# A change to a kernel

A Trainium2 kernel in raw Bass. Each change is traced through the code before it is run; then its result is given, and at the end why.

## The inputs

From the reference program:

~~~python
D_MODEL = 1024
BATCH = 1
SEQ = 512
DEPTH = 2
DEC_BATCH = 1
DEC_SEQ = 32
PAST_LEN = 512
CHUNK = 64
Q_BLOCK = 128
HEAD_DIM = 64
FOX_HEADS = 8
DIFF_HEADS = 4
RWKV_HEADS = 8
FOX_W = FOX_HEADS * HEAD_DIM
DIFF_W = DIFF_HEADS * 2 * HEAD_DIM
RWKV_W = RWKV_HEADS * HEAD_DIM
BRANCH_W = 512
N_BRANCH = 3
DECAY_LORA = 64
AAA_LORA = 64
GATE_LORA = 128
RWKV_IN = 3 * RWKV_W + DECAY_LORA + AAA_LORA + GATE_LORA
ROT_DIM = HEAD_DIM // 4
ROPE_THETA = 500000.0
N_MEM = 256
XATTN_HEADS = 4
XATTN_HEAD_DIM = 128
XATTN_W = XATTN_HEADS * XATTN_HEAD_DIM
FFN_HIDDEN = -(-8 * D_MODEL // (3 * 256)) * 256
IN_SPLITS = (FOX_W, FOX_W, FOX_W, FOX_HEADS, DIFF_W, DIFF_W, DIFF_W, RWKV_IN, N_BRANCH * D_MODEL)
IN_WIDTH = sum(IN_SPLITS)
RWKV_SPLITS = (RWKV_W, RWKV_W, RWKV_W, DECAY_LORA, AAA_LORA, GATE_LORA)
FORGET_BIAS_MEAN = 2.0
RMS_EPS = 1e-6
RWKV_GN_EPS = 64e-5
kernel_name = 'hybrid_fox_diff_rwkv7_stream_step'
~~~

The reference program's inputs, by name, type and shape:

~~~text
x_prompt: float32 [1, 512, 1024]
x_sample: float32 [1, 32, 1024]
mem_prompt: float32 [1, 256, 1024]
cache_fox_k: float32 [2, 1, 512, 8, 64]
cache_fox_v: float32 [2, 1, 512, 8, 64]
cache_fox_logf: float32 [2, 1, 512, 8]
cache_diff_k: float32 [2, 1, 512, 4, 2, 64]
cache_diff_v: float32 [2, 1, 512, 4, 128]
state_rwkv: float32 [2, 1, 8, 64, 64]
state_rwkv_shift: float32 [2, 1, 1792]
cache_mem_k: float32 [2, 1, 256, 4, 128]
cache_mem_v: float32 [2, 1, 256, 4, 128]
norm_mix_pre: float32 [2, 1024]
norm_mix_post: float32 [2, 1024]
w_in: float32 [2, 1024, 7944]
fox_forget_bias: float32 [2, 8]
diff_lambda: float32 [2, 4, 64]
diff_subln: float32 [2, 128]
rwkv_mu: float32 [2, 1792]
rwkv_w0: float32 [2, 512]
rwkv_w2: float32 [2, 64, 512]
rwkv_a0: float32 [2, 512]
rwkv_a2: float32 [2, 64, 512]
rwkv_g2: float32 [2, 128, 512]
rwkv_kk_scale: float32 [2, 512]
rwkv_ka: float32 [2, 512]
rwkv_rk: float32 [2, 8, 64]
rwkv_ln_gain: float32 [2, 512]
rwkv_ln_bias: float32 [2, 512]
w_branch: float32 [2, 3, 512, 1024]
w_out: float32 [2, 1024, 1024]
norm_x_pre: float32 [2, 1024]
norm_x_post: float32 [2, 1024]
norm_mem: float32 [2, 1024]
w_xq: float32 [2, 1024, 512]
w_xkv: float32 [2, 1024, 1024]
w_xo: float32 [2, 512, 1024]
norm_ffn_pre: float32 [2, 1024]
norm_ffn_post: float32 [2, 1024]
w_ffn_in: float32 [2, 1024, 5632]
w_ffn_out: float32 [2, 2816, 1024]
~~~

## The kernel

This version passes the check below. Parts that the changes do not touch are left out, as marked.

~~~python
from contextlib import ExitStack
import math
import numpy as np
import concourse.bass as bass
from concourse import mybir
F32 = mybir.dt.float32
BF16 = mybir.dt.bfloat16
F32R = mybir.dt.float32r
ACT = mybir.ActivationFunctionType
ALU = mybir.AluOpType
AX = mybir.AxisListType
ds = bass.ds
D_MODEL, SEQ, DEPTH, DEC_SEQ, PAST = 1024, 512, 2, 32, 512
# ... lines 14 to 81 left out
def constants():
# ... lines 83 to 104 left out
    lam = [0.8 - 0.6 * math.exp(-0.3 * l) for l in range(DEPTH)]
# ... lines 106 to 116 left out
def build_program(nc, A, C_const, C_rope, O):
# ... lines 118 to 122 left out
    with ExitStack() as ctx:
# ... lines 124 to 332 left out
        def half(t, h):
            return t[:, h * HT:(h + 1) * HT]
        def mid(ap, n):
            return ap.rearrange("p (a n) -> p a n", a=1)
        block = ctx.enter_context(nc.Block())
        @block.sync
        def _(sp):
            sp.dma_start(const("ident"), C_const[:, 0:P]).then_inc(ident_loaded, 16)
            for c in range(2):
                sp.dma_start(xtok[:, 0:4, c * 512:(c + 1) * 512],
                             A["x_prompt"][:, :, c * 512:(c + 1) * 512].rearrange("b (t p) d -> p (b t) d", p=P)) \
                    .then_inc((x_loaded, far_half)[c], 16)
                if c == 0:
# ... lines 346 to 352 stand in the diff
                    pos = n[0] % RING
                    n[0] += 1
                    sp.wait_ge(*last_use[pos])
                    last_use[pos] = use
                    if branch is not None:
                        src = A[name][ds(l, 1), branch:branch + 1].rearrange("l i (k p) n -> p (l i k) n", p=P)
                    else:
                        src = A[name][ds(l, 1)].rearrange("l (k p) n -> p (l k) n", p=P)
                    sp.dma_start(ring[:, pos, 0:kn, 0:width],
                                 src[:, row:row + kn, col:col + width]).then_inc(slot_loaded[pos], 16)
                load = sp.dma_start
                def after_phase(k):
# ... lines 365 to 371 stand in the diff
                            settle(sp)
                        sp.wait_ge(lf_stored, (l + 1) * 64)
                        settle(sp)
                        sp.wait_ge(fx_rows, l * 2 + min(it, 1) + 1)
                        settle(sp)
                        for h in range(2):
                            b, s = it % 2, fx_loaded[it % 2][h]
                            rows = lambda r: proj_d[it * P + r + 64 * h:it * P + r + 64 * h + 64, :]
                            hd = lambda name: A[name][ds(l, 1), :, :, it * 2 + h, :] \
                                .rearrange("l b (t p) d -> p (l b t) d", p=P)
                            sp.wait_ge(fx_free[h], g + 1)
                            load(FVR[b][0:64, h, :], rows(R_FV)).then_inc(s, 16)
                            load(FK[b][0:64, h, 0:T], rows(R_FK)).then_inc(s, 16)
                            load(FPK[b][:, h, :, :], hd("cache_fox_k")).then_inc(s, 16)
                            load(FQ[b][0:64, h, :], rows(R_FQ)).then_inc(s, 16)
                            load(FQ[b][64:65, h, :], dcum_d[0, it * 2 + h:it * 2 + h + 1, 0:T]).then_inc(s, 16)
# ... lines 388 to 394 stand in the diff
                        for i in range(2):
                            sp.wait_ge(late_stored[2 * n % 4 + i], 16 * (l * (N_LATE // 2) + n // 2 + 1))
                            settle(sp)
                        sp.wait_ge(df_free[h], g + 1)
                        load(DQ[h], rows(R_DQ)).then_inc(s, 16)
                        load(DK[h][:, 0:T], rows(R_DK)).then_inc(s, 16)
                        load(DVR[h], rows(R_DV)).then_inc(s, 16)
                        load(DPK[h], A["cache_diff_k"][ds(l, 1), :, :, ds(it * 2 + h, 1), :, :]
                             .rearrange("l b (t p) h c d -> p (l b t h) (c d)", p=P)).then_inc(s, 16)
                        load(DVT[h][:, 5:9, :], A["cache_diff_v"][ds(l, 1), :, :, ds(it * 2 + h, 1), :]
                             .rearrange("l b (t p) h d -> p (l b t h) d", p=P)).then_inc(s, 16)
                    fox_loads(0)
                    for q in (2, 3):
# ... lines 408 to 527 left out
        def _(pe):
# ... lines 529 to 597 left out
            def dense_first(l, g, v, rhs, need, sums=None):
                pe.wait_ge(split_done, l * SPLITS + v + 1 + 2)
                freed(l, g + 1)
                for k0 in range(0, KM, 2):
                    pe.wait_ge(x_split, l * X_SPLITS + need + k0 // 2 + 1)
                    for j in range(2):
                        for k in (k0, k0 + 1):
                            whi, wlo = (w[:, (v + j) % 2, k, :] for w in (WHI, WLO))
                            xhi, xlo = rhs(k)
                            for n, (w, x) in enumerate(((whi, xhi), (whi, xlo), (wlo, xhi))):
                                for h in range(2):
                                    ins = mm(PS[:, 2 * j + h, 0:HT], w, half(x, h), start=(k == 0 and n == 0),
                                             stop=(k == KM - 1 and n == 2))
                        if k == KM - 1:
                            ins.then_inc(tile_done, 1)
                    if sums is not None:
                        for a in (k0, k0 + 1):
# ... lines 615 to 621 stand in the diff
                tr(PS[:, 4, 0:NVEC], VR[0:NVEC, :], ident[0:NVEC, 0:NVEC]).then_inc(vec_turned, 1)
                norm_sums(l, 0)
                phase_end(pe, l, 0)
                def of_h_split(k):
                    return HH[:, k, :], hTR[:, k, :]
                dense_first(l, G_IN, 0, of_h_split, 0)
                for v in range(2, N_IN):
                    dense_split(l, G_IN + v, IN_PAIR[v], v, of_h_split, exact=(v == FORGET_AT), rot=IN_ROT[v])
                    if v == FORGET_AT + 1:
                        pe.wait_ge(tile_freed_dve, l * TILES + G_IN + FORGET_AT + 5)
                        pe.wait_ge(plf_loaded, 16 * (l + 1))
                        for b in range(4):
                            ins = tr(PS[0:8, 6, b * P:(b + 1) * P], PLF[:, b, :], ident)
# ... lines 635 to 645 left out
                        if h == 0:
                            pe.wait_ge(split_done, l * SPLITS + v + 2)
                        pe.wait_ge(late_evac, l * 2 * N_LATE + 2 * n + h + 1)
                    for k in range(k0, k0 + 4):
                        xhi, xlo = of_h_split(k)
                        whi, wlo = (w[:, v % 2, k, :] for w in (WHI, WLO))
                        for i, (w, x) in enumerate(((whi, xhi), (whi, xlo), (wlo, xhi))):
                            ins = mm(PS[:, 7, 0:HT], w, half(x, h), start=(k == 0 and i == 0), stop=(k == 7 and i == 2))
                    if k0 == 4:
                        ins.then_inc(late_done, 1)
                pe.wait_ge(lf_put, l + 1)
                late(0)
                pe.wait_ge(tile_freed_act, l * TILES + G_IN + N_IN + 4)
# ... lines 659 to 665 stand in the diff
                        job[0] += 1
                        pe.wait_ge(fx_put, g * 16 + j + 1)
                        settle(pe)
                        return PS[:, 4 + j % 2, :]
                    def fox_prologue(h):
                        pe.wait_ge(fx_loaded[it % 2][h], (l * 2 + it // 2 + 1) * 16 * 7)
                        b = put_bank()
                        for t in range(5):
                            w = P if t < 4 else DEC_SEQ
                            ins = tr(b[0:w, t * 64:(t + 1) * 64], FVR[it % 2][0:64, h, t * P:t * P + w], ident[0:64, 0:64])
                        ins.then_inc(fx_turned, 1)
                        b = put_bank()
                        for t in range(5):
# ... lines 679 to 738 left out
                    for k in range(13):
                        if k == 0:
                            fox_prologue(0)
                        if k == 4:
                            fox_prologue(1)
                        if k < 10 and k != 8:
                            fox_scores(k)
                        if k < (12 if it else 11):
                            late(12 * it + k + (0 if it else 1))
                        if k == 8:
                            fox_scores(k)
                        if 2 <= k <= 11:
                            jobs_of.append(job[0])
                            fox_turn(k - 2)
# ... lines 753 to 759 stand in the diff
                            late(s0)
                        pe.wait_ge(df_loaded[h], (g + 1) * 16 * 5)
                        for i, src in enumerate((DQ[h], DK[h])):
                            if i == 0 and (it, h) != (0, 0):
                                pe.wait_ge(df_rs, g * 2 + h)
                                settle(pe)
                            if i == 1:
                                pe.wait_ge(df_evac, g * 2 + h + 1)
                                settle(pe)
                            r = 2 * i if (it, h) == (0, 0) else 2 - 2 * i
                            for s in range(2):
                                ins = mm(PS[:, r + s, 0:HT], const("rot"), half(src, s), start=True,
                                         stop=True)
# ... lines 773 to 888 left out
                for p in range(4):
                    c = slice(p * P, (p + 1) * P)
                    for i, (w, x) in enumerate(((LW2[0:64, c], LXS[0:64, 0, :]), (LW2[64:128, c], LXS[64:128, 0, :]),
                                                (LG2[:, c], LXS[:, 1, :]))):
                        j = 3 * p + i
                        if j >= 3:
                            pe.wait_ge(lo_evac_act, l * 12 + j - 2)
                        for s in range(2):
                            ins = mm(PS[:, 2 * (j % 3) + s, 0:HT], w, half(x, s), start=True, stop=True)
                        ins.then_inc(lo_done, 1)
                    if p < 3:
                        both(1 + p)
                for q in (4, 5):
# ... lines 902 to 908 stand in the diff
                                ins = mm(PS[:, 2 + 2 * s, 0:hp], const("bdones"), src[:, s * hp:(s + 1) * hp], start=True,
                                         stop=True)
                            return ins
                        q0 = 6 + 4 * p
                        both(q0, it)
                        gate(q0 + 1, 0, it=it)
                        pe.wait_ge(rw_in, g * 2 + 1)
                        sums(W_RAW[:, 0, :]).then_inc(rw_sum, 1)
                        gate(q0 + 1, 1, it=it)
                        pe.wait_ge(rw_in, g * 2 + 2)
                        sums(W_RAW[:, 2, :]).then_inc(rw_sum, 1)
                        both(q0 + 2, it)
                        def three(gr, bank, at, step, pairs):
# ... lines 922 to 1133 left out
                    if k >= 3:
                        x_values(k - 3)
                pe.wait_ge(xa_evac, l * 4 + 4)
                for n in range(N_XO):
                    dense(l, G_XO + n, n % 3, U_XO + n, 4, lambda k, h: half(OX[:, k, :], h), rot=3)
                norm_added(l, 3)
                def ffn_in(it, n0, n_tiles):
                    for n in range(n0, n0 + n_tiles):
                        dense_split(l, G_FFI + n, n % 4, V_FFI + n, of_f, it=it, per=8)
                def of_f(k):
                    return HF[:, k, :], hTR[:, k, :]
                dense_first(l, G_FFI, V_FFI, of_f, 10, sums=4)
                ffn_in(0, 2, 1)
# ... lines 1147 to 1153 stand in the diff
                    for part, kn in enumerate(FFO_SPLIT):
                        dense_split(l, G_FFO + n, n % 3, V_FFO + 3 * n + part,
                                    lambda k, k0=k0: (GH[:, k0 + k, :], GL[:, k0 + k, :]), first=(part == 0),
                                    last=(part == 2), rot=3, ready=(g_ready, l * KF + k0) if n == 0 else None)
                        k0 += kn
                norm_added(l, 5)
                settle(pe)
            for c in range(2):
                pe.wait_ge(x_updated, DEPTH * 24 + 4 * c + 4)
                for b in range(5):
                    w = P if b < 4 else DEC_SEQ
                    j = 5 * c + b
                    if j >= 8:
# ... lines 1167 to 1171 left out
        def _(act):
# ... lines 1173 to 1191 left out
                f(SQ[:, a, :], xT[:, a, :], ACT.Square).then_inc(sq_act, 1)
            def norm_rstd(l, k, to=RS):
                act.wait_ge(sums_done, l * 6 + k + 1)
                for h in range(2):
                    f(half(RS, h), PS[:, SUM_OF[k] + h, 0:HT], ACT.Ln, scale=1.0 / D_MODEL, bias=eps[:, 0:1])
                act.drain()
                f(to, RS, ACT.Exp, scale=-0.5)
                act.drain().then_inc(rstd_ready, 1)
            def put_squared(l, k, g, n):
                tile(l, g + n)
                for h in range(2):
                    copy(half(hT[:, n, :], h), PS[:, 2 * (n % 3) + h, 0:HT])
                act.drain().then_inc(tile_freed_act, 1)
# ... lines 1205 to 1211 stand in the diff
                for a in range(KM):
                    norm_square(l, 0, a)
                norm_rstd(l, 0)
                phase_end(act, l, 0)
                act.wait_ge(lam_step, l * 2 + 1)
                f(small[:, 14:16], small[:, 12:14], ACT.Exp)
                act.drain().then_inc(lam_step, 1)
                e = 0
                for v, j in enumerate(IN_ORDER):
                    if j is None:
                        act.drain().then_inc(tile_freed_act, 1)
                        act.wait_ge(lf_step, l * 3 + 1)
                        f(TZ[0:8, 1, :], TZ[0:8, 0, :], ACT.Abs)
# ... lines 1225 to 1228 left out
                        act.drain().then_inc(lf_step, 1)
                        continue
                    act.wait_ge(est_free, l * 12 + e + 1)
                    tile(l, G_IN + v)
                    copy(half(EST[:, e % 4, :], 0), PS[:, 2 * IN_PAIR[v], 0:HT]).then_inc(tile_freed_act, 1)
                    e += 1
                    if v == FORGET_AT + 4:
                        act.wait_ge(lf_turned, 2 * l + 2)
                        copy(LFT[:, 0:4, :].rearrange("p a b -> p (a b)"), PS[:, 7, 0:32])
                        copy(LFT[0:DEC_SEQ, 4, :], PS[0:DEC_SEQ, 7, 32:40])
                        act.drain().then_inc(lf_put, 1)
                def late_put(q):
                    act.wait_ge(late_free, l * 2 * N_LATE + q + 1)
# ... lines 1242 to 1248 stand in the diff
                        job[0] += 1
                        act.wait_ge(fx_turned, g * 16 + j + 1)
                        return PS[:, 4 + j % 2, :]
                    def fox_prologue(h):
                        for to in (FVT, FKT):
                            b = next_job()
                            copy(to[it % 2][:, h, 0:4, :].rearrange("p a b -> p (a b)"), b[:, 0:256])
                            copy(to[it % 2][0:DEC_SEQ, h, 4, :], b[0:DEC_SEQ, 256:320])
                            act.drain().then_inc(fx_put, 1)
                        b = next_job()
                        copy(FK[it % 2][0:64, h, T:T + PAST], b[0:64, :]).then_inc(fx_put, 1)
                    def fox_exp(k):
                        i = FOX_TILES[k][1]
# ... lines 1262 to 1271 left out
                        else:
                            copy(FPT[:, k % 2, 0:P], b[:, 0:P])
                            copy(FPT[0:32, k % 2, P:P + 32], b[0:32, P:P + 32])
                            act.drain().then_inc(fx_put, 1)
                    for k in range(12):
                        if k == 0:
                            fox_prologue(0)
                        if k == 4:
                            fox_prologue(1)
                        if k < 10:
                            fox_exp(k)
                        if k % 2 == (1 if it else 0):
                            late_put(6 * it + k // 2)
# ... lines 1285 to 1291 stand in the diff
                        act.wait_ge(df_turned, g * 18 + 9 * h + 2)
                        copy(DK[h][:, T:T + PAST], PS[:, 5, :]).then_inc(df_put, 1)
                        q0 = 24 + 7 * (2 * it + h)
                        late_put(q0)
                        act.wait_ge(df_turned, g * 18 + 9 * h + 3)
                        copy(DKT[h][:, 0:4, :].rearrange("p a b -> p (a b)"), PS[:, 4, :]).then_inc(df_put, 1)
                        act.wait_ge(df_turned, g * 18 + 9 * h + 4)
                        copy(DVT[h][0:32, 4, :], PS[0:32, 5, 0:P])
                        copy(DKT[h][0:32, 4, :], PS[0:32, 5, P:2 * P])
                        act.drain().then_inc(df_put, 1)
                        late_put(q0 + 1)
                        for k in range(7):
                            if k < 5:
# ... lines 1305 to 1361 left out
                            src, to = PS[:, 2 * (j % 3) + s, 0:HT], half(LO[:, 4 * i + p, :], s)
                            if i == 0:
                                f(to, src, ACT.Sigmoid, bias=vec("rwkv_w0", p))
                            elif i == 1:
                                f(to, src, ACT.Sigmoid, bias=vec("rwkv_a0", p))
                            else:
                                copy(to, src)
                        act.drain().then_inc(lo_evac_act, 1)
                    if p < 3:
                        gate_evac(1 + p)
                exps_and_logs()
                for q in (4, 5):
                    gate_evac(q)
# ... lines 1375 to 1381 stand in the diff
                        f(RTMP[:, 2, :], RTMP[:, 0, :], ACT.Exp)
                        f(RTMP[:, 3, :], RTMP[:, 0, :], ACT.Exp, scale=-1.0)
                        f(RTMP[:, 1, :], RTMP[:, 1, :], ACT.Exp)
                        gate_evac(q0, it)
                        gate_cast(q0 + 2, it)
                        act.wait_ge(rw_clip, g * 2 + 2)
                        f(KX, KX, ACT.Ln)
                        act.drain()
                        f(KX, KX, ACT.Exp, scale=-0.5, bias=eps[:, 2:3])
                        act.drain().then_inc(rw_exps, 1)
                        for n in (1, 2):
                            gate_evac(q0 + n, it)
                            gate_cast(q0 + n + 2, it)
# ... lines 1395 to 1515 left out
                norm_rstd(l, 3)
                for a in range(0, KM, 2):
                    for b in (a, a + 1):
                        act.wait_ge(x_updated, l * 24 + 16 + b + 1)
                        settle(act)
                        f(HF[:, b, :], xT[:, b, :], ACT.Copy, scale=vec("norm_ffn_pre", b)).then_inc(h_ready, 1)
                    for b in (a, a + 1):
                        norm_square(l, 4, b)
                norm_rstd(l, 4, RSF)
                def sigmoids(it, s0, n_slots):
                    for s in range(s0, s0 + n_slots, 2):
                        for m in range(2):
                            n = 2 * s + m
# ... lines 1529 to 1535 stand in the diff
                for n in range(N_FFO):
                    put_squared(l, 5, G_FFO, n)
                norm_rstd(l, 5)
            for c in range(2):
                for b in range(0, 5, c + 1):
                    w = P if b < 4 else DEC_SEQ
                    act.wait_ge(end_turned, 5 * c + b + 1)
                    copy(otok[0:w, b, c * 512:(c + 1) * 512], PS[0:w, (5 * c + b) % 8, :]).then_inc(end_put, 1)
        @block.vector
        def _(dve):
            tt, ts, stt, copy = dve.tensor_tensor, dve.tensor_scalar, dve.scalar_tensor_tensor, dve.tensor_copy
            dve.memset(ones[:, :], 1.0)
            dve.memset(eps[:, 0:1], RMS_EPS)
# ... lines 1549 to 1601 left out
                copy(hi, src)
            def split_unit(l, v, it=0, per=0, depth=None):
                n, kn = unit_of(v), depth or depth_of(v)
                hi, lo, w = (x.rearrange("p k n -> p (k n)")
                             for x in (WHI[:, v % 2, 0:kn, :], WLO[:, v % 2, 0:kn, :], ring[:, n % RING, 0:kn, :]))
                dve.wait_ge(slot_loaded[n % RING], 16 * (l * USES[n % RING] + n // RING + 1 + it * (per // RING)))
                take_high(hi, w)
                dve.drain()
                tt(lo, w, hi.bitcast(F32), ALU.subtract)
                dve.drain().then_inc(split_done, 1)
            def split_x(src, hi, lo, tiles):
                for a in range(0, tiles, 2):
                    hi_a, lo_a, src_a = (x[:, a:a + 2, :].rearrange("p a n -> p (a n)") for x in (hi, lo, src))
# ... lines 1615 to 1621 stand in the diff
                split_unit(l, 1)
                phase_end(dve, l, 0)
                prenorm_split(l, 0, "norm_mix_pre", HH)
                dve.wait_ge(vec_loaded, (l + 1) * 16 * 19)
                tt(lamp[:, :, :], lam4[:, 0:4:2, :], lam4[:, 1:4:2, :], ALU.mult)
                dve.drain()
                dve.tensor_reduce(small[:, 12:14], lamp[:, :, :], AX.X, ALU.add)
                dve.drain().then_inc(lam_step, 1)
                dve.wait_ge(lam_step, l * 2 + 2)
                c0 = _c["lam"][0]
                tt(small[:, 16:17], small[:, 15:16], small[:, 14:15], ALU.subtract)
                dve.drain()
                tt(small[:, 16:17], small[:, 16:17], CB[:, ds(l + c0, 1)], ALU.subtract)
# ... lines 1635 to 1661 left out
                        copy(LFX[0:8, 0:T], AF[0:8, :])
                        dve.drain()
                        dve.tensor_tensor_scan(DC[0:8, 0:SEQ], ones_row[:, 0:SEQ], LFX[0:8, 0:SEQ], 0.0, ALU.mult, ALU.add)
                    if v == FORGET_AT + 3:
                        dve.tensor_tensor_scan(DC[0:8, T:T + PAST], ones_row[:, 0:PAST], LFX[0:8, T:T + PAST], 0.0,
                                               ALU.mult, ALU.add)
                        dve.drain()
                        dve.tensor_tensor_scan(DC[0:8, SEQ:T], ones_row[:, 0:DEC_SEQ], LFX[0:8, SEQ:T],
                                               DC[0:8, T + PAST - 1:T + PAST], ALU.mult, ALU.add)
                        dve.drain()
                        ts(NDC[0:8, :], DC[0:8, :], -1.0, None, ALU.mult)
                        dve.drain().then_inc(dc_ready, 1)
                def late_split(n):
# ... lines 1675 to 1681 stand in the diff
                        dve.wait_ge(fx_scores, g * 10 + k + 1)
                        dve.tensor_reduce(FST[0:m, k % 3, 0:1], bank_on(k % 3)[0:m, 0:n], AX.X, ALU.max,
                                          negate=True).then_inc(fx_max, 1)
                    def fox_norm(k):
                        h, i = FOX_TILES[k]
                        m, n = (P, (i + 1) * P) if i < 4 else (DEC_SEQ, T)
                        dve.wait_ge(fx_exp, g * 10 + k + 1)
                        dve.reciprocal(FST[0:m, k % 3, 2:3], FST[0:m, k % 3, 1:2])
                        dve.drain()
                        ts(FP[0:m, k % 3, 0:n], FP[0:m, k % 3, 0:n], FST[0:m, k % 3, 2:3], None, ALU.mult) \
                            .then_inc(fx_norm, 1)
                    def fox_scale(h):
                        dve.wait_ge(fx_loaded[it % 2][h], (l * 2 + it // 2 + 1) * 16 * 7)
# ... lines 1695 to 1709 left out
                            fox_max(k)
                        if k >= 1:
                            fox_norm(k - 1)
                        if k in (3, 8):
                            late_split(3 * it + k // 8)
                        if (it, k) == (0, 3):
                            dve.wait_ge(est_free, l * 12 + 16)
                            dve.wait_ge(lf_stored, (l + 1) * 64)
                            dve.memset(FQ[1][64:66, :, :], 1.0)
                            dve.memset(FK[1][64:66, :, :], 1.0)
                            dve.drain().then_inc(fx_rows, 1)
                    late_split(3 * it + 2)
                    fox_evac(1)
# ... lines 1723 to 1729 stand in the diff
                            r = 2 * i if (it, h) == (0, 0) else 2 - 2 * i
                            for s in range(2):
                                tt(half(DTMP, s), PS[:, r + s, 0:HT], half(ROPE[:, 1, :], s), ALU.mult)
                            tt(x[:, 0:T], x[:, 0:T], ROPE[:, 0, :], ALU.mult)
                            dve.drain()
                            tt(x[:, 0:T], x[:, 0:T], DTMP, ALU.add)
                            dve.drain()
                            if i == 0:
                                ts(x, x, HEAD_DIM ** -0.5, None, ALU.mult)
                                dve.drain()
                            dve.sem_inc(df_rotated, 1)
                        s0 = 48 + 14 * (2 * it + h)
                        def late_split_at(i):
# ... lines 1743 to 1807 left out
                gate_split(6)
                def gate_rest(q, it=0):
                    v = V_GATE + q
                    c = unit_of(v)
                    kn = depth_of(v)
                    hi, lo, w = (x.rearrange("p k n -> p (k n)") for x in (
                        WHI[:, v % 2, 0:kn, :], WLO[:, v % 2, 0:kn, :], ring[:, c % RING, 0:kn, :]))
                    dve.wait_ge(gt_cast, l * CASTS + q - 6 + it * 8)
                    tt(lo, w, hi.bitcast(F32), ALU.subtract)
                    dve.drain().then_inc(split_done, 1)
                for h in range(2):
                    dve.wait_ge(df_free[h], l * 2 + 3)
                for t in (Rx, Kx, Vx, LWx, Ax):
# ... lines 1821 to 1827 stand in the diff
                        BEf, KHf = (z.rearrange("p a b -> p (a b)") for z in (BE, KH))
                        T0, T1, T2 = (W_RAW[:, i, :] for i in range(3))
                        L, LM = RTMP[:, 0, :], RTMP[:, 1, :]
                        EL, EN, EM = RTMP[:, 2, :], RTMP[:, 3, :], RTMP[:, 1, :]
                        def dvec(name, i):
                            return VT[:, ds(it * 2 + (_v[name] + p + i), 1)]
                        dve.wait_ge(rw_loaded, (g + 1) * 16 * RW_LOADS)
                        dve.memset(W_RAW[:, :, 0:1], 0.0)
                        for i in range(3):
                            copy(W_RAW[:, i, SEQ + 1:SEQ + 2], dvec("state_rwkv_shift", 4 * i))
                        dve.drain()
                        def differences(i, dif):
                            raw = W_RAW[:, i, :]
# ... lines 1841 to 2076 left out
                def products(it, s0, n_slots):
                    for s in range(s0, s0 + n_slots, 2):
# ... lines 2079 to 2084 left out
                            for h in range(2):
                                tt(half(SGF[:, 2 * m, :], h), PS[:, 2 * (n % 4) + h, 0:HT], half(RSF, h), ALU.mult)
                            dve.drain().then_inc(tile_freed_dve, 1)
                        for m in range(2):
                            n = 2 * s + m
                            tile(l, G_FFI + n + 2, it, 8)
                            split_unit(l, V_FFI + n + 4, it, 8)
                            gw = GW[:, m, :]
                            for h in range(2):
                                tt(half(gw, h), PS[:, 2 * ((n + 2) % 4) + h, 0:HT], half(RSF, h), ALU.mult)
                            dve.drain().then_inc(tile_freed_dve, 1)
                            tt(gw, gw, SGF[:, 2 * m, :], ALU.mult)
                            dve.drain()
# ... lines 2098 to 2109 stand in the diff
                for v in range(22):
                    n, part = divmod(v, 3)
                    if part == 2:
                        tile(l, G_FFO + n)
                    else:
                        dve.wait_ge(part_used, l * 16 + 2 * n + part + 1)
                    split_unit(l, V_FFO + v + 2)
                    if part == 0 and 2 <= n <= KM - 2:
                        add_square(l, 5, n - 1)
                postnorm(l, 5, "norm_ffn_post")
            for b in (1, 3):
                dve.wait_ge(end_turned, 5 + b + 1)
                copy(otok[:, b, 512:], PS[:, (5 + b) % 8, :]).then_inc(end_put2, 1)
        @block.gpsimd
        def _(pool):
            dma = pool.dma_start
            def wait(sem_, value):
                pool.wait_ge(sem_, value)
                settle(pool)
            for s_ in (*fx_free, *fx_free, *df_free, xs_free, gt_free, gt_free):
# ... lines 2130 to 2136 stand in the diff
                    if name == "rwkv_rk":
                        src = a.rearrange("l (r h) d -> (l r) (h d)", r=4)
                    elif name == "state_rwkv_shift":
                        src = a.rearrange("l b (r c) -> (l b r) c", c=P)
                    else:
                        src = a.rearrange("l (r c) -> (l r) c", c=P)
                    dma(VR[row:row + n, :], src).then_inc(vec_loaded, 16)
                dma(small[0:8, 20:21], A["fox_forget_bias"][ds(l, 1)].rearrange("l h -> h l"),
                    allow_slow_non_contiguous=True).then_inc(vec_loaded, 16)
                dma(lam4[:, :, :].rearrange("p a b -> p (a b)"),
                    A["diff_lambda"][ds(l, 1)].rearrange("l a b -> l (a b)").to_broadcast([P, 256])) \
                    .then_inc(vec_loaded, 16)
                dma(PLF[:, :, :], A["cache_fox_logf"][ds(l, 1)].rearrange("l b (t p) h -> p (l b t) h", p=P)) \
# ... lines 2150 to 2171 left out
                        dma(p_fox_logf[ds(l, 1)].rearrange("l b (t p) h -> p (l b t) h", p=P), LFT[:, 0:4, :]) \
                            .then_inc(lf_stored, 16)
                        dma(s_fox_logf[ds(l, 1)].rearrange("l b t h -> (l b t) h"), LFT[0:DEC_SEQ, 4, :]) \
                            .then_inc(lf_stored, 16)
                for e in (10, 11):
                    est_kept(e)
                def late_kept(q):
                    wait(late_stored[q % 4], 16 * (l * (N_LATE // 2) + q // 4 + 1))
                    pool.sem_inc(late_free, 1)
                def late_store(q):
                    wait(late_evac, l * 2 * N_LATE + q + 2)
                    r, h = (12 + LATE_ORDER[q // 2]) * P, q % 2
                    dma(proj_d[r:r + P, h * HT:(h + 1) * HT], ESTL[:, q % 4, :]).then_inc(late_stored[q % 4], 16)
# ... lines 2185 to 2191 stand in the diff
                            dma(op[ds(l, 1), :, :, it * 2 + h, :].rearrange("l b (t p) d -> p (l b t) d", p=P),
                                t[it % 2][:, h, 0:4, :]).then_inc(fx_stored[h], 16)
                            dma(os_[ds(l, 1), :, :, it * 2 + h, :].rearrange("l b t d -> (l b t) d"),
                                t[it % 2][0:DEC_SEQ, h, 4, :]).then_inc(fx_stored[h], 16)
                        for q in ((0, 1), (2, 3, 4, 5))[h]:
                            late_store(6 * it + q)
                    for h in range(2):
                        wait(fx_evac, g * 2 + h + 3)
# ... lines 2200 to 2206 stand in the diff
                        wait(df_put, g * 18 + 9 * h + 4)
                        dma(p_diff_v[ds(l, 1), :, :, ds(it * 2 + h, 1), :]
                            .rearrange("l b (t p) h d -> p (l b t h) d", p=P), DVT[h][:, 0:4, :]) \
                            .then_inc(df_stored[h], 16)
                        dma(s_diff_v[ds(l, 1), :, :, ds(it * 2 + h, 1), :].rearrange("l b t h d -> (l b t h) d"),
                            DVT[h][0:DEC_SEQ, 4, :]).then_inc(df_stored[h], 16)
                        dma(p_diff_k[ds(l, 1), :, :, ds(it * 2 + h, 1), :, :]
                            .rearrange("l b (t p) h c d -> p (l b t h) (c d)", p=P), DKT[h][:, 0:4, :]) \
                            .then_inc(df_stored[h], 16)
                        dma(s_diff_k[ds(l, 1), :, :, ds(it * 2 + h, 1), :, :]
                            .rearrange("l b t h c d -> (l b t h) (c d)"), DKT[h][0:DEC_SEQ, 4, :]) \
                            .then_inc(df_stored[h], 16)
                        for q in range(q0 + 1, q0 + 6):
# ... lines 2220 to 2240 left out
                def lora_store(p):
                    wait(lo_evac_act, l * 12 + 3 * p + 3)
                    wait(lo_evac_dve, l * 4 + p + 1)
                    if p >= 1:
                        wait(lo_stored, 16 * (l * 4 + p))
                    dma(proj_d[R_LW:R_END, :].rearrange("(i a p) t -> p i a t", a=4, p=P)[:, :, p, :],
                        LO[:, p:12:4, :]).then_inc(lo_stored, 16)
                gate_store(0)
                for p in range(4):
                    lora_store(p)
                    if p < 3:
                        gate_store(1 + p)
                for q in (4, 5):
# ... lines 2254 to 2260 stand in the diff
                        wait(rw_fin, g + 1)
                        for h in range(2):
                            r = slice(64 * h, 64 * h + 64)
                            for i, o in enumerate((p_state, s_state)):
                                dma(o[ds(l, 1), :, ds(it * 4 + (2 * p + h), 1), :, :].rearrange("l b h v k -> (l b h v) k"),
                                    XS[r, i, :]).then_inc(rw_stored, 16)
                        gate_store(q0 + 3, it)
                        wait(rw_stored, (g + 1) * 64)
                        pool.sem_inc(xs_free, 1)
                        wait(rp_done, g + 1)
                gate_kept(21)
                wait(shift_stored, (l + 1) * 32)
                phase_end(pool, l, 1)
# ... lines 2274 to 2294 left out
_L = DEPTH
# ... lines 2296 to 2320 left out
~~~

## The check

Each version is built for the chip and then run in the instruction-level simulator with its race detector on. The run must end, and the outputs must be finite and agree with the reference within bounds. A version can fail by a data race, a semaphore race, a deadlock, NaN or inf, wrong values, a read of memory that it has not written, or a refusal by the build. The simulator fills memory that was never written with NaN and refuses most reads of bytes that still belong to an earlier tile.

## Change 1, to the kernel above

~~~diff
--- before.py
+++ after.py
@@ -346,7 +346,7 @@
                     sp.dma_start(xtok[0:DEC_SEQ, 4, :], A["x_sample"].rearrange("b t d -> (b t) d")) \
                         .then_inc(x_loaded, 16)
             sp.dma_start(CB[:, P:NCONST], C_const[:, P:NCONST]).then_inc(consts_loaded, 16)
-            with sp.Fori(0, DEPTH) as l:
+            for l in range(DEPTH):
                 n = [0]
                 last_use = [(split_done, l * SPLITS + 1)] * RING
                 def unit(name, row, kn, col, use, width=P, branch=None):
@@ -365,7 +365,7 @@
                     sp.wait_ge(bar, (l * NBAR + k + 1) * 4)
                 def branch_loads():
                     def fox_loads(it):
-                        g = sp.snap(l * 4 + it)
+                        g = l * 4 + it
                         for r in range(3):
                             e = 3 * it + r
                             sp.wait_ge(est_stored[e % 4], 16 * (l * 3 + e // 4 + 1))
@@ -388,7 +388,7 @@
                             load(FK[b][65:66, h, :], dcum_d[1, it * 2 + h:it * 2 + h + 1, :]).then_inc(s, 16)
                             load(FVT[b][:, h, 5:9, :], hd("cache_fox_v")).then_inc(s, 16)
                     def diff_loads(it, h):
-                        g = sp.snap(l * 2 + it)
+                        g = l * 2 + it
                         s = df_loaded[h]
                         rows = lambda r: proj_d[ds(it * 256 + (r + P * h), P), :]
                         n = 8 + 2 * it + h
@@ -615,7 +615,7 @@
                             norm_sum(l, sums, a)
             def of_h(k, h):
                 return half(hT[:, k, :], h)
-            with pe.Fori(0, DEPTH) as l:
+            for l in range(DEPTH):
                 pe.wait_ge(vec_loaded, (l + 1) * 16 * 19)
                 pe.wait_ge(tile_freed_act, l * TILES + 4)
                 settle(pe)
@@ -659,7 +659,7 @@
                 pe.wait_ge(tile_freed_dve, l * TILES + G_IN + N_IN + 4)
                 settle(pe)
                 for it in range(FOX_HEADS // 2):
-                    g = pe.snap(l * 4 + it)
+                    g = l * 4 + it
                     job = [0]
                     def put_bank():
                         j = job[0]
@@ -753,7 +753,7 @@
                         if k >= 3:
                             fox_values(k - 3)
                 for it in range(DIFF_HEADS // 2):
-                    g = pe.snap(l * 2 + it)
+                    g = l * 2 + it
                     for h in range(2):
                         s0 = 4 * 12 + 14 * (2 * it + h)
                         if (it, h) == (0, 0):
@@ -902,7 +902,7 @@
                     both(q)
                 for it in range(RWKV_HEADS // 4):
                     for p in range(2):
-                        g = pe.snap((l * 2 + it) * 2 + p)
+                        g = (l * 2 + it) * 2 + p
                         hp = TP // 2
                         def sums(src):
                             for s in range(2):
@@ -1147,7 +1147,7 @@
                 pe.wait_ge(rstd_ready, l * 6 + 5)
                 settle(pe)
                 ffn_in(0, 3, 1)
-                with pe.Fori(0, 5) as it:
+                for it in range(5):
                     ffn_in(it, 4, 8)
                 for n in range(N_FFO):
                     k0 = 0
@@ -1205,7 +1205,7 @@
                 f(SQ_OF[k][:, n, :], hT[:, n, :], ACT.Square).then_inc(sq_act, 1)
             def tile(l, g, it=0, per=0):
                 act.wait_ge(tile_done, l * TILES + g + 1 + it * per)
-            with act.Fori(0, DEPTH) as l:
+            for l in range(DEPTH):
                 act.wait_ge(vec_turned, l + 1)
                 copy(VT[:, 0:NVEC], PS[:, 4, 0:NVEC])
                 act.drain().then_inc(vec_ready, 1)
@@ -1242,7 +1242,7 @@
                     act.wait_ge(late_done, l * 2 * N_LATE + q + 1)
                     copy(ESTL[:, q % 4, :], PS[:, 7, 0:HT]).then_inc(late_evac, 1)
                 for it in range(FOX_HEADS // 2):
-                    g = act.snap(l * 4 + it)
+                    g = l * 4 + it
                     job = [0]
                     def next_job():
                         j = job[0]
@@ -1285,7 +1285,7 @@
                         if k >= 2:
                             fox_put(k - 2)
                 for it in range(DIFF_HEADS // 2):
-                    g = act.snap(l * 2 + it)
+                    g = l * 2 + it
                     for h in range(2):
                         act.wait_ge(df_turned, g * 18 + 9 * h + 1)
                         copy(DVT[h][:, 0:4, :].rearrange("p a b -> p (a b)"), PS[:, 4, :]).then_inc(df_put, 1)
@@ -1375,7 +1375,7 @@
                 gate_cast(7)
                 for it in range(RWKV_HEADS // 4):
                     for p in range(2):
-                        g = act.snap((l * 2 + it) * 2 + p)
+                        g = (l * 2 + it) * 2 + p
                         KX = W_RAW[:, 0, :]
                         q0 = 6 + 4 * p
                         act.wait_ge(rw_clip, g * 2 + 1)
@@ -1529,7 +1529,7 @@
                             act.wait_ge(tile_freed_dve, l * TILES + G_FFI + n + 1 + 4 + it * 8)
                             f(SGF[:, 2 * m + 1, :], SGF[:, 2 * m, :], ACT.Sigmoid)
                             act.drain().then_inc(tile_freed_act, 1 if m == 0 else 3)
-                with act.Fori(0, 5) as it:
+                for it in range(5):
                     sigmoids(it, 0, 4)
                 sigmoids(0, 20, 2)
                 exps_and_logs()
@@ -1615,7 +1615,7 @@
                     take_high(hi_a, src_a)
                     dve.drain()
                     tt(lo_a, src_a, hi_a.bitcast(F32), ALU.subtract).then_inc(x_split, 1)
-            with dve.Fori(0, DEPTH) as l:
+            for l in range(DEPTH):
                 dve.wait_ge(vec_ready, l + 1)
                 copy(small[:, 24:24 + KM], VT[:, _v["norm_ffn_post"]:_v["norm_ffn_post"] + KM])
                 split_unit(l, 0)
@@ -1675,7 +1675,7 @@
                     dve.wait_ge(late_done, l * 2 * N_LATE + 2 * n + 2)
                     split_unit(l, V_LATE + n + 2)
                 for it in range(FOX_HEADS // 2):
-                    g = dve.snap(l * 4 + it)
+                    g = l * 4 + it
                     def fox_max(k):
                         h, i = FOX_TILES[k]
                         m, n = (P, (i + 1) * P) if i < 4 else (DEC_SEQ, T)
@@ -1723,7 +1723,7 @@
                 dve.wait_ge(rope_loaded, 16 * (l + 1))
                 settle(dve)
                 for it in range(DIFF_HEADS // 2):
-                    g = dve.snap(l * 2 + it)
+                    g = l * 2 + it
                     for h in range(2):
                         for i, x in enumerate((DQ[h], DK[h])):
                             dve.wait_ge(df_rot, g * 4 + 2 * h + i + 1)
@@ -1821,7 +1821,7 @@
                     dve.memset(t[:, T:TP], 0.0)
                 for it in range(RWKV_HEADS // 4):
                     for p in range(2):
-                        g = dve.snap((l * 2 + it) * 2 + p)
+                        g = (l * 2 + it) * 2 + p
                         X = (Rx, Kx, Vx)
                         q0 = 6 + 4 * p
                         DIF = KR.rearrange("p a b -> p (a b)")
@@ -2098,12 +2098,12 @@
                             dve.wait_ge(tile_freed_act, l * TILES + G_FFI + n + 1 + 4 + it * 8)
                             tt(gw, gw, SGF[:, 2 * m + 1, :], ALU.mult)
                             dve.drain()
-                            g_hi, g_lo = (x[:, s + m:s + m + 1, :] if isinstance(it, int) else
+                            g_hi, g_lo = (x[:, it * 4 + s + m:it * 4 + s + m + 1, :] if isinstance(it, int) else
                                           x[:, ds(it * 4 + (s + m), 1), :] for x in (GH, GL))
                             take_high(g_hi, mid(gw, T))
                             dve.drain()
                             tt(g_lo, mid(gw, T), g_hi.bitcast(F32), ALU.subtract).then_inc(g_ready, 1)
-                with dve.Fori(0, 5) as it:
+                for it in range(5):
                     products(it, 0, 4)
                 products(0, 20, 2)
                 dve.sem_inc(tile_freed_dve, N_FFO)
@@ -2130,7 +2130,7 @@
                 pool.sem_inc(s_, 1)
             pool.sem_inc(late_free, 4)
             pool.sem_inc(est_free, 4)
-            with pool.Fori(0, DEPTH) as l:
+            for l in range(DEPTH):
                 for name, row in _v.items():
                     a = A[name][ds(l, 1)]
                     n = NVEC_OF[name]
@@ -2185,7 +2185,7 @@
                     if q >= 2:
                         late_kept(q - 2)
                 for it in range(FOX_HEADS // 2):
-                    g = pool.snap(l * 4 + it)
+                    g = l * 4 + it
                     for h in range(2):
                         wait(fx_put, g * 16 + (3, 8)[h] + 2)
                         for t, op, os_ in ((FVT, p_fox_v, s_fox_v), (FKT, p_fox_k, s_fox_k)):
@@ -2200,7 +2200,7 @@
                         wait(fx_stored[h], (g + 1) * 64)
                         pool.sem_inc(fx_free[h], 1)
                 for it in range(DIFF_HEADS // 2):
-                    g = pool.snap(l * 2 + it)
+                    g = l * 2 + it
                     for h in range(2):
                         q0 = 24 + 7 * (2 * it + h)
                         late_store(q0)
@@ -2254,7 +2254,7 @@
                     gate_store(q)
                 for it in range(RWKV_HEADS // 4):
                     for p in range(2):
-                        g = pool.snap((l * 2 + it) * 2 + p)
+                        g = (l * 2 + it) * 2 + p
                         q0 = 6 + 4 * p
                         for n in range(3):
                             gate_store(q0 + n, it)
~~~

### Trace

1. Hunks in diff order.
- Sync: `sp.Fori(0, DEPTH)` becomes `range(DEPTH)`. The two `sp.snap` values g (fox `l * 4 + it`, diff `l * 2 + it`) become plain expressions. They touch slot_loaded, split_done, fx_free, df_free and late_stored.
- Tensor: same for l, for three g (fox, diff, rwkv), and for `pe.Fori(0, 5) as it` around `ffn_in(it, 4, 8)`. They touch tile_done, split_done, fx_put, df_* and rw_in.
- Scalar: same for l, three g, and the five-trip FFN loop `sigmoids(it, 0, 4)`.
- Vector: same for l, three g, and the FFN loop `products(it, 0, 4)`. The static form of g_hi, g_lo becomes `x[:, it * 4 + s + m:it * 4 + s + m + 1, :]` over GH and GL.
- Gpsimd: same for l and three g.
- No allocation, tag, bank number or semaphore increment is altered.

2. Sync loop. `n = [0]` and `last_use = [(split_done, l * SPLITS + 1)] * RING` stand in the body. Before, the body was traced once with l symbolic. Now it is traced twice, and both lists are rebuilt each time. With l=0 the first loads into each ring position wait for 1; with l=1 they wait for SPLITS+1. Those are the values the register form gave at run time. Had the lists stood outside the loop, layer 1 would have continued with `n[0]` from layer 0; they are inside, so positions begin again at 0. The consumer agrees: `ring[:, n % RING, ...]` with `16 * (l * USES[n % RING] + n // RING + 1 ...)` counts uses per layer.

3. Could a closure bind the wrong l? `unit`, `after_phase`, `branch_loads`, `fox_loads` and `diff_loads` are defined inside the body, and `branch_loads` calls `fox_loads(0)` within it. Each trip makes new functions and uses them before l advances, as far as the printed calls show. `of_h_split`, `late`, `fox_prologue`, `late_split`, `fox_max` and `late_store` are likewise defined in the body. Helpers outside the body, such as `tile(l, g, ...)`, `split_unit(l, v, ...)`, `dense_first(l, ...)` and `norm_rstd(l, ...)`, take l as an argument. This closes for the printed helpers.

4. Are plain integers legal where registers stood? `ds(l, 1)` now takes 0 and 1. The earlier version already gave `ds` integers: `ds(it * 2 + h, 1)` in `diff_loads` and the gpsimd diff loop, where it comes from a Python range, and `ds(it * 256 + (r + P * h), P)`. So `A["cache_diff_k"][ds(l, 1), :, :, ds(it * 2 + h, 1), :, :]` merges one more size-one dimension of the same kind. `CB[:, ds(l + c0, 1)]` gives column c0 for l=0 and c0+1 for l=1, the two lam columns of DEPTH=2. Shapes are unchanged.

5. Wait values. Fox g: l=0 gives 0..3; l=1 gives 4..7. The first loads wait `fx_free[h] >= g + 1` = 1, met by the pool's starting `sem_inc(s_, 1)`, where the list names each fx_free twice, so it starts at 2. The last waits for 8; the pool adds one per `(g, h)`. Rwkv g: (0,0,0)=0, (0,1,1)=3, (1,0,0)=4, (1,1,1)=7; the pool waits `rw_stored >= (g + 1) * 64`, 64 to 512. Is any new immediate zero or negative? `gt_cast` at `l * CASTS + q - 6 + it * 8` could be 0 if `gate_rest(6)` is called at l=0; a wait for 0 is met at once. `lo_evac_act` uses `l * 12 + j - 2` only for j >= 3, so at least 1. Nothing printed goes negative.

6. FFN indices, tensor side. `ffn_in(it, 4, 8)` runs n=4..11 for it=0..4 with tile banks `n % 4`. At it=0 the global tiles are 4..11; at it=4 they are 36..43. The first four tiles come from `dense_first` (0, 1), `ffn_in(0, 2, 1)` and `ffn_in(0, 3, 1)`: total 44 = 2 x 22, with FFN_HIDDEN = 2816 = 22 x 128. The `it=it, per=8` arguments now fold to integers with the same values.

7. FFN, vector side. Does the integer it pick the wrong branch? `isinstance(it, int)` is now true for every call. The old static branch, `x[:, s + m:s + m + 1, :]`, would have overwritten tiles 0..3 five times. The altered line has `it * 4 + s + m`. By hand: it=0, s=0, m=0 gives 0; it=0, s=2, m=1 gives 3; it=2, s=0, m=1 gives 9; it=4, s=2, m=1 gives 19. Then `products(0, 20, 2)` gives 20 and 21. Tiles 0..21 are each written once, and `GH[:, k0 + k, :]` reads them behind `ready=(g_ready, l * KF + k0)`. The slice keeps the [P, 1, T] shape that `mid(gw, T)` supplies, and the range stays inside 22 tiles. This closes at the altered line.

8. FFN handshakes at trip edges. In products, the wait is `tile_freed_act, l * TILES + G_FFI + n + 1 + 4 + it * 8`. With n = 2s+m and s in {0, 2}, n is 0, 1, 4, 5. At it=1 and n=0 it is 8 above the it=0 value. Scalar increments `1 if m == 0 else 3` give 4 per pair of slots, thus 8 per trip. Per trip the vector engine increments tile_freed_dve four times per s, also 8. The counts agree.

9. Does removing the loop's branch remove an order within one engine? The Vector skill page says the DRAIN after every op does not make a same-engine read-after-write safe, and counts a loop's branch among instructions the sequencer handles alone, so the branch was no drain. At a vector trip edge the last instruction is `tt(g_lo, mid(gw, T), g_hi..., ALU.subtract)` without a drain. The next trip reaches `tt(half(gw, h), ...)`, writing GW[:, 0], only after the drains in the SGF product and split_unit. The s=0 to s=2 edge in the body has the same sequence. `sigmoids` ends with `act.drain()`.

10. Layer edge. The tensor body ends with `norm_added(l, 5)` and `settle(pe)`; scalar ends with `norm_rstd`, which drains; the printed part of the pool's body ends with `phase_end(pool, l, 1)`. Layer 1 starts behind `vec_loaded`, `tile_freed_act`, `vec_turned` and `vec_ready`. The end of `postnorm` is left out. Dynamic instruction order and semaphore values per engine are those of the looped program, so no new pair of accesses appears.

11. Left out: sync's FFN and rwkv loads, any remaining loop or `snap` there, and other type tests. Code grows about twofold, more in the FFN; nothing printed bounds it, and the Trainium skill gives an instruction cache size but no program length limit.

12. Weighing. The change is an unrolling that keeps every count. The riskiest new access is the static GH/GL write, closed by `it * 4 + s + m`. What remains is an unseen line that needs a register. The forecast is a pass.

Verdict before the run: it passes the check (chance of passing: 80 in 100).

### Result

The version passed the check.

## Why change 1 passed

A near version read memory that it had not written, or went out of bounds:

~~~text
RuntimeError: Attempt to read data for sbuf tensor U_r_51 (id: 27) accessed memory that's potentially conflicting with
  - U (line 125, 
~~~

From that version to this one:

~~~diff
--- before.py
+++ after.py
@@ -2099,5 +2099,5 @@
                             tt(gw, gw, SGF[:, 2 * m + 1, :], ALU.mult)
                             dve.drain()
-                            g_hi, g_lo = (x[:, s + m:s + m + 1, :] if isinstance(it, int) else
+                            g_hi, g_lo = (x[:, it * 4 + s + m:it * 4 + s + m + 1, :] if isinstance(it, int) else
                                           x[:, ds(it * 4 + (s + m), 1), :] for x in (GH, GL))
                             take_high(g_hi, mid(gw, T))
~~~

The riskiest edit is in the vector engine's FFN loop. Under `dve.Fori(0, 5)`, `it` was not a Python integer, so the loop took the `ds(it * 4 + (s + m), 1)` form. The integer branch served only calls such as `products(0, 20, 2)`, where `it` is 0, so its missing `it` did no harm.

With `for it in range(5)`, every call takes the integer branch. The changed `it * 4 + s + m` writes tiles 0..3 at `it` = 0 and 16..19 at `it` = 4. `products(0, 20, 2)` then writes 20 and 21, so all 22 tiles of GH and GL are written once per layer.

The near version differs only in this index, `s + m`. By the code it writes tiles 0..3 five times and never 4..19, while each `g_ready` increment still happens. The tensor engine's wait is therefore met and it reads `GH[:, k0 + k, :]` and `GL[:, k0 + k, :]` where these tiles were not produced. The message refuses a read through `U_r_51` of bytes that conflict with `U`. Likely `U_r_51` is the view behind GH or GL over reused space; the message is cut and the declarations are left out.

The index comes from the code; the refusal of a stale read is the checker's rule.

The trace in hindsight. The forecast was right. Step 7 decided it: it saw that `isinstance(it, int)` becomes true for every call, that the old branch would have rewritten tiles 0..3 five times, and that the altered index covers 0..21. Recounting gives 3 for `it`=0, s=2, m=1; 9 for `it`=2, s=0, m=1; and 19 for `it`=4, s=2, m=1. Steps 5, 6 and 8 also recount correctly.

Step 8's count of four vector increments per s rests partly on left-out lines, as does step 10 at the layer edge. The pass settles the doubt of steps 11 and 12 about unseen lines that need a register, and about program length, for the build and the simulator; no run on a chip is shown.

To carry over. When a register loop becomes a Python loop, look for code that branches on the index's type, and check by hand that the integer branch uses the loop index and covers every slot its reader takes.
